# A change to a kernel

A Trainium2 kernel in raw Bass. Each change is traced through the code before it is run; then its result is given, and at the end why.

## The inputs

From the reference program:

~~~python
D_MODEL = 1024
BATCH = 1
SEQ = 256
DEPTH = 4
N_MIXERS = 3
HEAD_DIM = 64
PLE_DIM = 256
D_FF = 4 * D_MODEL
NORM_EPS = 1e-6
NEG_INF = -1e30
Q_BLOCK = 128
REL_BUCKETS = 32
REL_MAX_DIST = 128
REL_HEADS = D_MODEL // HEAD_DIM
DA_HEADS = D_MODEL // (2 * HEAD_DIM)
DA_IN = 3 * D_MODEL
NSA_HEADS = D_MODEL // HEAD_DIM
NSA_KV_GROUPS = 4
NSA_GROUP_SIZE = NSA_HEADS // NSA_KV_GROUPS
NSA_CMP_LEN = 32
NSA_CMP_STRIDE = 16
NSA_CMP_HIDDEN = 256
NSA_SEL_LEN = 64
NSA_TOP_N = 16
NSA_WINDOW = 512
NSA_Q_CHUNK = 64
NSA_FORCE_SCORE = 1e4
NSA_KV_DIM = NSA_KV_GROUPS * HEAD_DIM
NSA_IN = NSA_HEADS * HEAD_DIM + 6 * NSA_KV_DIM + 3 * NSA_HEADS
FOX_HEADS = D_MODEL // HEAD_DIM
FOX_IN = 3 * D_MODEL + FOX_HEADS
N_DA = (DEPTH + 2) // 3
N_NSA = (DEPTH + 1) // 3
N_FOX = DEPTH // 3
DEPTH_2 = 2
D_FF_2 = 2816
SSD_EXPAND = 2
SSD_D_INNER = SSD_EXPAND * D_MODEL
SSD_HEAD_DIM = 64
SSD_HEADS = SSD_D_INNER // SSD_HEAD_DIM
SSD_GROUPS = 4
SSD_HPG = SSD_HEADS // SSD_GROUPS
def setup_inputs(seed=0):
    out = dict(first_inputs(seed))
    for name, value in second_inputs(seed + 1).items():
        if name != "x":
            out[name + "_2"] = value
    return out
def setup_inputs(seed=0):
    import zlib
    import numpy as np
    out = dict(_drawn_inputs(seed))
    spreads = {}
    factors = {'da_subln': 2.905,
     'ln_ffn1_2': 8.0,
     'ln_mix_2': 7.162,
     'conv_b_2': 30.361,
     'd_skip_2': 28.112,
     'ssd_norm_2': 39.371,
     'q_lora_norm_2': 8.0,
     'kv_lora_norm_2': 8.0,
     'q_norm_2': 8.0,
     'k_norm_2': 8.0,
     'ln_ffn2_2': 8.0}
    for name, (base, spread) in spreads.items():
        noise = np.random.default_rng([zlib.crc32(name.encode()), seed]).standard_normal(out[name].shape)
        drawn = base * np.exp(spread * noise) if base else spread * noise
        out[name] = __import__('jax').numpy.asarray(drawn.astype(out[name].dtype))
    for name, factor in factors.items():
        out[name] = (out[name] * factor).astype(out[name].dtype)
    return out
~~~

## The kernel

This version passes the check below. Parts that the changes do not touch are left out, as marked.

~~~python
import math
from contextlib import ExitStack, contextmanager
import numpy as np
import concourse.bass as bass
from concourse import mybir
from concourse.alu_op_type import AluOpType as ALU
F32 = mybir.dt.float32
F32R = mybir.dt.float32r
I32 = mybir.dt.int32
ACT = mybir.ActivationFunctionType
AX = mybir.AxisListType
P = 128
D = 1024
S = 256
NT = S // P
DC = D // P
# ... lines 17 to 32 left out
        self.eng, self.n, self.per, self.i, self.last = eng, {}, {}, None, None
        self.m = 0
    def adds(self, s, k=1):
        self.n[s] = self.n.get(s, 0) + k
        self.last = s
        return k
    def skip(self, s, k=1):
        self.n[s] = self.n.get(s, 0) + k
# ... lines 41 to 45 left out
    def next(self, s, k=1):
        self.skip(s, k)
        return self.sofar(s)
# ... lines 49 to 111 left out
def build(nc, d, out, stop=None):
    ctx = ExitStack()
    with ctx:
        sb = lambda n, s, dt=F32: ctx.enter_context(nc.sbuf_tensor(n, s, dt))
        sem = lambda n: ctx.enter_context(nc.semaphore(n))
# ... lines 117 to 119 left out
        xT = sb("xT", [P, DC, S])
        yT = sb("yT", [P, DC, S])
        ahl = sb("ahl", [P, DC, 2, S], F32R)
        ah, al = ahl[:, :, 0, :], ahl[:, :, 1, :]
        ar = sb("ar", [P, 14336])
        ar_r = sb("ar_r", [P, 4096], F32R)
        ident = sb("ident", [P, P])
# ... lines 127 to 133 left out
        ps = ctx.enter_context(nc.psum_tensor("ps", [P, 8, 512], F32))
# ... lines 135 to 139 left out
        s_mm = sem("s_mm")
        s_md = sem("s_md")
        s_wd = sem("s_wd")
        s_in = sem("s_in")
# ... lines 144 to 146 left out
        s_gr = sem("s_gr")
# ... lines 148 to 150 left out
        s_gn = sem("s_gn")
# ... lines 152 to 156 left out
        s_a = sem("s_a")
# ... lines 158 to 169 left out
        s_oh = sem("s_oh")
        s_ol = sem("s_ol")
# ... lines 172 to 181 left out
        s_tp = sem("s_tp")
# ... lines 183 to 196 left out
        s_g = sem("s_g")
# ... lines 198 to 206 left out
        s_mix = sem("s_mix")
        s_mixp = sem("s_mixp")
        s_mixa = sem("s_mixa")
# ... lines 210 to 242 left out
        s_xt = sem("s_xt")
        s_fr = sem("s_fr")
        s_km = sem("s_km")
# ... lines 246 to 251 stand in the diff
        s_h0 = sem("s_h0")
        s_l0 = sem("s_l0")
        s_qv = sem("s_qv")
# ... lines 255 to 299 left out
        bank = lambda b: ps[:, b, :].rearrange("p (g t) -> p g t", g=2)
# ... lines 301 to 305 left out
        def load(E, parts, size, least=P * 8):
# ... lines 307 to 313 left out
            sizes.append(max(size, least))
            landed.append(E.n[s_raw[slot]])
        def sp_cols(E, w, cols, kc):
# ... lines 317 to 328 stand in the diff
        def act_hi_half(E, part):
            n, half = E.m, S * DC // 2
            E.eng.wait_ge(*((s_raw[n], landed[n]) if part else (s_rawh[n], 16)))
# ... lines 332 to 335 left out
        def dve_lo_half(E, part):
# ... lines 337 to 340 left out
            nc.vector.tensor_tensor(wl[:, n, c], raw[:, n, c], wh[:, n, c].bitcast(F32), ALU.subtract).then_inc(done, E.adds(done))
            E.m += part
        def sp_wide(E, w, cols, kc=DC):
# ... lines 344 to 365 left out
        def sp_glu(E, w13, w2, between=None):
# ... lines 367 to 371 left out
            for u in range(n):
# ... lines 373 to 375 left out
                if u == 4 and between is not None:
                    between(E)
# ... lines 378 to 387 left out
        def dve_lo(E):
            n = E.m
            if n >= len(sizes):
                return
            E.m += 1
            slot = n % NS
            E.eng.wait_ge(s_hi, n + 1)
            nc.vector.tensor_tensor(wl[:, slot, 0:sizes[n]], raw[:, slot, 0:sizes[n]], wh[:, slot, 0:sizes[n]].bitcast(F32), ALU.subtract).then_inc(s_lo, E.adds(s_lo))
# ... lines 396 to 407 left out
        def pe_T(E, xa, xb, b0, s, cols=S, kc=DC, k0=0, first=True, final=True, width=S, between=None):
# ... lines 409 to 430 left out
        def pe_wide(E, b0, s, between=None, at=DC - 1):
# ... lines 432 to 448 left out
        def dve_halves(E, b0, dst):
            E.eng.wait_ge(s_md, E.next(s_md))
            nc.vector.tensor_copy(dst, ps[:, b0:b0 + 2, S:]).then_inc(s_d, E.adds(s_d))
            E.eng.wait_ge(s_d, E.sofar(s_d))
            nc.vector.tensor_tensor(dst, ps[:, b0:b0 + 2, 0:S], dst, ALU.add).then_inc(s_hs, E.adds(s_hs))
            E.eng.wait_ge(s_hs, E.sofar(s_hs))
        def pe_pair(E, b0, s, after=None, xa=ah, xb=al, first=True, final=True, s2=None, high=True, highs=DC):
# ... lines 456 to 458 left out
            for k in range(DC):
                if k or not high:
                    E.eng.wait_ge(s_ol, E.next(s_ol))
# ... lines 462 to 467 left out
                else:
                    E.eng.wait_ge(s_oh, E.sofar(s_oh) + 1)
# ... lines 470 to 473 left out
                    E.eng.wait_ge(s_ol, E.next(s_ol))
# ... lines 475 to 479 left out
        def pe_rows(E, xa, xb, out, s, cols=512, kcs=(4, 4)):
# ... lines 481 to 492 left out
        def act_copy(E, dsts, b0):
            for n, dst in enumerate(dsts):
                E.eng.wait_ge(s_mm, E.next(s_mm))
                nc.scalar.activation(dst, bank(b0 + n) if len(dst.shape) == 3 else ps[:, b0 + n, :], ACT.Copy).then_inc(s_ev, E.adds(s_ev))
# ... lines 497 to 520 left out
        def pe_added_sums(E, b, s=s_qv):
# ... lines 522 to 525 left out
        def act_square(E, pair, src, s=s_sq):
            nc.scalar.activation(sq[:, 2 * pair:2 * pair + 2, :], src, ACT.Square).then_inc(s, E.adds(s))
        def act_std(E, nch, b):
            E.eng.wait_ge(s_ss, E.next(s_ss))
            nc.scalar.activation(std, ps[:, b, S:S + 2], ACT.Sqrt, scale=1.0 / (nch * P), bias=epsc).then_inc(s_std, E.adds(s_std))
        epsc = sm[:, 612:613]
# ... lines 532 to 542 left out
        def act_normed(E):
            for c in range(DC):
                E.eng.wait_ge(s_fr, E.next(s_fr))
                E.eng.wait_ge(s_un, E.next(s_un))
                nc.scalar.activation(ah[:, c, :], tn[:, c, :], ACT.Copy).then_inc(s_oh, E.adds(s_oh))
        def dve_normed(E, gcol):
            def low(c):
                E.eng.wait_ge(s_oh, E.next(s_oh))
                nc.vector.tensor_tensor(al[:, c, :], tn[:, c, :], ah[:, c, :].bitcast(F32), ALU.subtract).then_inc(s_ol, E.adds(s_ol))
# ... lines 552 to 557 left out
        def act_scaled(E, gcol, squares=True, his=(), chunks=range(DC), freed=False):
            for c in chunks:
# ... lines 560 to 565 left out
                if gcol is None:
                    nc.scalar.activation(ah[:, c, :], xT[:, c, :], ACT.Copy).then_inc(s_oh, E.adds(s_oh))
                else:
                    nc.scalar.activation(ah[:, c, :], xT[:, c, :], ACT.Copy, scale=gcol(c)).then_inc(s_oh, E.adds(s_oh))
                if squares and c % 2:
                    act_square(E, c // 2, xT[:, c - 1:c + 1, :], s_qd)
        def dve_scaled(E, gcol, c):
            E.eng.wait_ge(s_oh, E.next(s_oh))
            if gcol is None:
                nc.vector.tensor_tensor(al[:, c, :], xT[:, c, :], ah[:, c, :].bitcast(F32), ALU.subtract).then_inc(s_ol, E.adds(s_ol))
            else:
                nc.vector.scalar_tensor_tensor(out=al[:, c, :], in0=xT[:, c, :], scalar=gcol(c), in1=ah[:, c, :].bitcast(F32),
                                               op0=ALU.mult, op1=ALU.subtract).then_inc(s_ol, E.adds(s_ol))
        ssq = view(sm, 616, [P, NT, 2])
        def act_rows_post(E, gcol, squares, ahead):
# ... lines 581 to 585 left out
            def square(q, h):
                E.eng.wait_ge(s_mm, E.next(s_mm))
                nc.scalar.activation(sq[:, 4 * q + 2 * h:4 * q + 2 * h + 2, :], bank(4 + 2 * q + h), ACT.Square, accum_out=ssq[:, q, h:h + 1]).then_inc(s_yq, E.adds(s_yq))
            def part(q):
                E.eng.wait_ge(s_yq, E.sofar(s_yq))
                nc.scalar.activation(ssq[:, q, 0:1], ssq[:, q, 0:1], ACT.Identity, scale=1.0 / D, bias=epsc).then_inc(s_yh, E.adds(s_yh))
            def root(q):
                E.eng.wait_ge(s_yh, E.sofar(s_yh))
                E.eng.wait_ge(s_yq, E.sofar(s_yq))
                nc.scalar.activation(std[:, q:q + 1], ssq[:, q, 1:2], ACT.Sqrt, scale=1.0 / D, bias=ssq[:, q, 0:1]).then_inc(s_yd, E.adds(s_yd))
# ... lines 596 to 601 left out
            nc.scalar.activation(orow[:, 1, 0:512], ps[:, 6, :], ACT.Copy, scale=r2[:, 1:2]).then_inc(s_ywa, E.adds(s_ywa))
# ... lines 603 to 645 left out
        def pe_out_rows(E, blk, u, q, split=False):
# ... lines 647 to 649 left out
            if split:
# ... lines 651 to 654 left out
                E.eng.wait_ge(s_ol, E.next(s_ol, 2))
# ... lines 656 to 661 left out
        def pe_outs(E, late, added=None, us=range(4), split=()):
            for u in us:
                if u not in split:
                    E.eng.wait_ge(s_ol, E.next(s_ol, 2))
# ... lines 666 to 690 left out
        def pe_down(E, u, n, s, after=None):
# ... lines 692 to 704 left out
        def pe_down_rows(E, u, n, s, ring=4, glu=False):
# ... lines 706 to 799 left out
        def pe_embed(E, s, mid=None):
# ... lines 801 to 890 left out
        def pe_glu(E, s_up, final=False, high=True):
# ... lines 892 to 933 left out
        def act_glu(E, final=False):
# ... lines 935 to 995 left out
        def dve_added(E, scale, gcol=None, los=(0, 0, 0, 1), s=s_x, ready=s_md, b0=4):
# ... lines 997 to 1019 left out
        def pe_strip(E, kind, b, m, blk, s=s_mm):
# ... lines 1021 to 1030 left out
        def act_strip(E, kind, i, b, rooted="k", hi=True):
# ... lines 1032 to 1061 left out
        def pe_attention_strips(E, score, value, wide, evicted, scd, rooted="k", tail=None):
# ... lines 1063 to 1126 left out
        def pe_da_attention(E, score, evicted, scd, turned):
# ... lines 1128 to 1188 left out
            E.eng.wait_ge(s_ol, E.next(s_ol, 2))
# ... lines 1190 to 1201 left out
        def act_da_attention(E, first, gain, middle):
# ... lines 1203 to 1205 left out
            def square(j):
                E.eng.wait_ge(s_od, E.next(s_od))
                if E.seen(s_hn, 1):
                    E.eng.wait_ge(s_hn, E.sofar(s_hn, 1))
                for q in range(NT):
                    act = nc.scalar.activation(osq[:, j % 2, q, :], o4[:, q, j, :], ACT.Square, accum_out=hs[:, 8 * q + j:8 * q + j + 1])
                act.then_inc(s_hn, E.adds(s_hn))
# ... lines 1213 to 1290 left out
        def dve_scaled_scores(E, j, pt, kind, table):
# ... lines 1292 to 1294 left out
            for q, (a, b) in enumerate(COLS):
                w = b - a
                scale = 0.125 if kind == "fox" else r8[:, q:q + 1]
# ... lines 1298 to 1305 left out
        def act_attention(E, n, strips=None, rooted="k", deep=16, tail=None, first=None, early=(), before={}):
# ... lines 1307 to 1335 left out
        def dve_attention(E, n, kind, table, wide=64, strips=None, deep=16, tail=None, ahead=(), post={}):
# ... lines 1337 to 1362 left out
            for j in range(n):
# ... lines 1364 to 1381 left out
                else:
# ... lines 1383 to 1385 left out
                    for _ in range(min(lows, 1) if j + 2 != n else 0):
# ... lines 1387 to 1390 left out
                    for _ in range(lows - 1):
                        dve_lo(E)
            if tail is not None:
# ... lines 1394 to 1403 left out
        def pe_turn_bank(E, b, src):
            for c in (2 * b, 2 * b + 1):
                for q in range(NT):
                    o = ps[:, b, (c % 2) * S + q * P:(c % 2) * S + (q + 1) * P]
                    last = nc.tensor.transpose(o, src[:, q, c * P:(c + 1) * P], ident[:, :])
            last.then_inc(s_tp, E.adds(s_tp))
# ... lines 1410 to 1417 left out
        def act_turn(E, scale=1.0, oh=None, banks=range(4)):
            oh = ah if oh is None else oh
            for b in banks:
                E.eng.wait_ge(s_tp, E.next(s_tp))
                for c in (2 * b, 2 * b + 1):
                    sc = scale(c) if callable(scale) else scale
                    last = nc.scalar.activation(oh[:, c, :], bank(b)[:, c % 2, :], ACT.Copy, scale=sc)
                last.then_inc(s_uh, E.adds(s_uh))
        def dve_turn(E, scale=1.0, oh=None, ol=None, banks=range(4)):
            oh, ol = (ah, al) if oh is None else (oh, ol)
            for b in banks:
                E.eng.wait_ge(s_uh, E.next(s_uh))
                for c in (2 * b, 2 * b + 1):
                    sc = scale(c) if callable(scale) else scale
                    last = nc.vector.scalar_tensor_tensor(out=ol[:, c, :], in0=bank(b)[:, c % 2, :], scalar=sc, in1=oh[:, c, :].bitcast(F32),
                                                          op0=ALU.mult, op1=ALU.subtract)
                last.then_inc(s_ol, E.adds(s_ol, 2))
        xrow = orow
        grow = view(ar, 2048, [P, P])
        g2row = view(ar, 2176, [P, P])
# ... lines 1438 to 1445 left out
        packs, at = [], 0
        for name, n in (("da_subln", 2), ("ln_ffn1_2", 16), ("ln_mix_2", 16), ("ln_ffn2_2", 16), ("ssd_norm_2", 32),
                        ("q_lora_norm_2", 8), ("kv_lora_norm_2", 4), ("nsa_cmp_pe", 32)):
            G2[name] = at
            packs.append((name, at, n))
            at += n
        n2 = at
        flat = lambda ap: ap.rearrange({1: "a -> a", 2: "a b -> (a b)", 3: "a b c -> (a b c)", 4: "a b c d -> (a b c d)"}[len(ap.shape)])
        DA_L = [0, 3]
        n_in, n_gn, n_const = 32, 16 * len(packs), 16 * 8
        flip = view(ar, 10240, [P, P])
        bfc = view(sm, 126, [P, 1])
# ... lines 1458 to 1472 stand in the diff
            e.dma_start(lrow[:, :], flat(d["da_lambda"]).partition_broadcast(P)).then_inc(s_const, 16)
            e.dma_start(cinv[:, :], d["c_inv"]).then_inc(s_const, 16)
            e.dma_start(mask[:, :], d["c_mask"]).then_inc(s_const, 16)
            e.dma_start(bfc[0:H64, :], flat(d["fox_b_f"]).rearrange("(h a) -> h a", a=1)).then_inc(s_const, 16)
            e.dma_start(cmaskv[:, :, :], d["c_cmask"].rearrange("p (q n) -> p q n", q=NT)).then_inc(s_const, 16)
            for n, w2 in enumerate((cw2k, cw2v)):
# ... lines 1479 to 1484 stand in the diff
            e.dma_start(bias[:, :, :], bass.AP(scratch.tensor, 0, [[1, P], [512, H64], [1, S]])).then_inc(s_rows, 16)
        FLIPS = (0, 2, 3, 1), (0, 2, 3, 1)
        def pe_flip(E, half):
# ... lines 1488 to 1490 left out
            for i, b in enumerate(FLIPS[half]):
# ... lines 1492 to 1496 left out
                nc.tensor.matmul(ps[:, 2 + b, :], flip[:, :], bias[:, at:at + 2, :].rearrange("p h k -> p (h k)"), start=True, stop=True).then_inc(s_tp, E.adds(s_tp))
        def act_flip(E, half):
            for b in FLIPS[half]:
                at = 8 * half + 2 * b
                E.eng.wait_ge(s_tp, E.next(s_tp))
                last = nc.scalar.activation(bias[:, at:at + 2, :], bank(2 + b), ACT.Copy)
                if half == 0:
                    last.then_inc(s_fl, 1)
            if half:
# ... lines 1506 to 1530 stand in the diff
                E.eng.wait_ge(s_ol, E.next(s_ol))
                if k == 0:
                    E.eng.wait_ge(s_h0, 1)
                if k == 4:
                    E.eng.wait_ge(s_hi, 1)
                for m, c in enumerate(cols):
                    nc.tensor.matmul(bank(b0)[:, m, :], a[:, k, c], ah[:, k], start=m == 0 and k == 0, stop=False)
                    nc.tensor.matmul(bank(b0)[:, m, :], a[:, k, c], al[:, k], start=False, stop=False)
                if k == 0:
                    E.eng.wait_ge(s_l0, 1)
                if k == 4:
# ... lines 1542 to 1547 stand in the diff
        def pe_halves(E, b0, s):
            a, b = wv(wh, E.m, S, DC), wv(wl, E.m, S, DC)
            for k in range(DC):
                if k == 0:
# ... lines 1552 to 1554 left out
                for m in range(2):
                    c = slice(m * P, (m + 1) * P)
                    last = mm3(bank(b0)[:, m, :], a[:, k, c], b[:, k, c], ah[:, k], al[:, k], m == 0 and k == 0, m == 1 and k == DC - 1)
            n = E.m
# ... lines 1559 to 1585 stand in the diff
            nc.scalar.activation(g2[:, 0:n2], ps[:, 3, 0:n2], ACT.Copy)
            act_square(E, 3, xT[:, 6:8, :], s_qd)
            act_hi(E)
            act_std(E, DC, 3)
            act_hi(E)
        def act_lam(E):
            E.eng.wait_ge(s_mix, E.next(s_mix))
            nc.scalar.activation(lsum[:, :, :], lsum[:, :, :], ACT.Exp).then_inc(s_mixa, E.adds(s_mixa))
        def dve_start(E, gcol):
# ... lines 1595 to 1613 stand in the diff
            dve_lo(E)
        def dve_lam(E):
            E.eng.wait_ge(s_const, n_const)
# ... lines 1617 to 1619 left out
            nc.vector.tensor_reduce(lsum[:, :, :], lprod[:, :, :, :], AX.X, ALU.add).then_inc(s_mix, E.adds(s_mix))
        def dve_lam_end(E):
            E.eng.wait_ge(s_mixa, E.next(s_mixa, 2))
            for n, layer in enumerate(DA_L):
                nc.vector.tensor_scalar(lamn[:, n:n + 1], lsum[:, n, 1:2], lsum[:, n, 0:1], -LAM_INIT[layer], ALU.subtract, ALU.add).then_inc(s_d, E.adds(s_d))
                nc.vector.tensor_scalar(subl[:, n:n + 1], g2[:, n:n + 1], 1.0 - LAM_INIT[layer], None, ALU.mult).then_inc(s_d, E.adds(s_d))
        g1 = lambda layer, which: (lambda c: gT[:, (layer * 4 + which) * DC + c:(layer * 4 + which) * DC + c + 1])
        gg = lambda name, layer, n: (lambda c: g2[:, G2[name] + layer * n + c:G2[name] + layer * n + c + 1])
        def sp_qkv(E, w, between=None, narrow=None):
# ... lines 1629 to 1635 stand in the diff
                    if between is not None:
                        between(E)
                    if narrow is not None:
                        sp_cols(E, narrow, 16, 8)
        def pe_first(E, b, s=s_mm):
# ... lines 1641 to 1644 left out
        ready1 = view(sm, 651, [P, 1])
# ... lines 1646 to 1651 left out
            pe_strip(E, "v", b, 1, blk)
        def pe_da(E, layer):
            evicted, scd = evictions(E, "k"), E.n.get(s_scd, 0)
# ... lines 1655 to 1661 stand in the diff
                pe_pair(E, 0, s_mm, s2=s_km)
            pe_value_strip(E, 6)
            if layer:
                E.eng.wait_ge(s_st, E.next(s_st))
            if layer == 0:
# ... lines 1667 to 1672 left out
                E.eng.wait_ge(s_mixa, E.next(s_mixa, 2))
# ... lines 1674 to 1680 left out
            def turned(banks):
                for b in banks:
                    E.eng.wait_ge(s_mix, E.next(s_mix))
                    pe_turn_bank(E, b, orow)
            pe_da_attention(E, score, evicted, scd, turned)
            E.skip(s_mixa, 2)
        def act_da(E, layer):
            gain = lambda c: subl[:, layer // 3:layer // 3 + 1]
            def middle():
                act_subln(E, 0)
                act_exp_ready(E)
# ... lines 1692 to 1704 left out
            act_da_attention(E, lambda: act_hi(E), gain, middle)
        h3 = hs.rearrange("p (q j) -> p q j", q=NT)
        def act_exp_ready(E):
            nc.scalar.activation(ready1, epsc, ACT.Exp)
        def act_subln(E, half):
            E.eng.wait_ge(s_hn, E.sofar(s_hn))
            h = h3[:, :, 4 * half:4 * half + 4]
            nc.scalar.activation(h, h, ACT.Sqrt, scale=1.0 / P, bias=epsc).then_inc(s_mixa, E.adds(s_mixa))
            E.skip(s_mix, 2)
        def dve_subln(E, half):
            E.eng.wait_ge(s_mixa, E.next(s_mixa))
# ... lines 1716 to 1719 left out
            for b in (2 * half, 2 * half + 1):
                o, r = o4[:, :, 2 * b:2 * b + 2, :], h3[:, :, 2 * b:2 * b + 2]
                nc.vector.tensor_tensor(o, o, r.unsqueeze(3).to_broadcast([P, NT, 2, P]), ALU.mult).then_inc(s_mix, E.adds(s_mix))
# ... lines 1723 to 1762 left out
        def pe_fox_attention(E, score, evicted, scd):
# ... lines 1764 to 1813 left out
            E.eng.wait_ge(s_ol, E.next(s_ol, 2))
# ... lines 1815 to 1819 left out
            E.eng.wait_ge(s_ol, E.next(s_ol, 2))
# ... lines 1821 to 1832 left out
        def act_forget(E):
            act_hi(E)
            E.eng.wait_ge(s_mix, E.next(s_mix))
            nc.scalar.activation(fn[0:H64, :], fn[0:H64, :], ACT.Exp).then_inc(s_a, E.adds(s_a))
            E.eng.wait_ge(E.last, E.sofar(E.last))
            nc.scalar.activation(fn[0:H64, :], fn[0:H64, :], ACT.Ln, bias=1.0).then_inc(s_mixa, E.adds(s_mixa))
# ... lines 1839 to 1878 left out
        def dve_fox(E):
            nc.vector.tensor_tensor(fpk, ident[:, 0:16:2], ident[:, 32:48:2], ALU.add).then_inc(s_d, E.adds(s_d))
            for at in (65, 97):
                E.eng.wait_ge(s_d, E.sofar(s_d))
                nc.vector.tensor_tensor(fpk, fpk, ident[:, at:at + 16:2], ALU.add).then_inc(s_d, E.adds(s_d))
# ... lines 1884 to 1898 left out
            nc.vector.scalar_tensor_tensor(out=fn[h, :], in0=fx[h, :], scalar=-1.0, in1=fx[h, :], op0=ALU.mult, op1=ALU.min).then_inc(s_mix, E.adds(s_mix))
            dve_lo(E)
            E.eng.wait_ge(s_mixa, E.next(s_mixa))
            nc.vector.tensor_tensor(fm[h, :], fm[h, :], fn[h, :], ALU.subtract).then_inc(s_d, E.adds(s_d))
# ... lines 1903 to 1925 left out
            def low(c, n):
                E.eng.wait_ge(s_uh, E.next(s_uh))
                x = yT[:, c:c + 2, :] if n == 2 else bank(FOUT[c])[:, 0:1, :]
                nc.vector.tensor_tensor(al[:, c:c + n, :], x, ah[:, c:c + n, :].bitcast(F32), ALU.subtract).then_inc(s_ol, E.adds(s_ol, n))
# ... lines 1930 to 2163 left out
        def act_nsa(E):
# ... lines 2165 to 2206 left out
            def between(j):
                if j in (0, 4):
                    queries(j // 2 + 1)
                elif j == 1:
                    E.eng.wait_ge(s_gz, 1)
                    nc.scalar.activation(ge, gz, ACT.Exp, scale=-2.0 * math.sqrt(2.0 / math.pi)).then_inc(s_gx, 1)
                elif j == 5:
                    E.eng.wait_ge(s_kd, E.next(s_kd))
                    act_keys(E, 1, 7)
                elif j == 6:
                    E.eng.wait_ge(s_mm, E.next(s_mm))
                    act_values(E, vwin, 7)
                elif j == 9:
                    E.eng.wait_ge(s_cm, 1)
                    nc.scalar.activation(pc[:, :, :, 0:NCMP], pc[:, :, :, 0:NCMP], ACT.Exp).then_inc(s_cx, 1)
                elif j in (11, 14):
                    E.eng.wait_ge(s_ct, {11: 1, 14: 2}[j])
                    nc.scalar.activation(pcT, ps[:, 7, :].rearrange("p (g n) -> p g n", g=4), ACT.Copy).then_inc(s_cc, 1)
                if j < 7:
                    act_hi(E)
# ... lines 2227 to 2258 left out
        def dve_nsa(E):
# ... lines 2260 to 2304 left out
            def between(j):
                if j == 0:
                    E.eng.wait_ge(s_gu, 1)
                    step(nc.vector.tensor_tensor, gz, gu, gu, ALU.mult)
                    step(nc.vector.tensor_scalar, gz, gz, 0.044715, 1.0, ALU.mult, ALU.add)
                    nc.vector.tensor_tensor(gz, gz, gu, ALU.mult).then_inc(s_gz, 1)
                elif j == 1:
                    E.eng.wait_ge(s_gx, 1)
                    step(nc.vector.tensor_scalar, ge, ge, 1.0, None, ALU.add)
                    step(nc.vector.reciprocal, ge, ge)
                    nc.vector.tensor_tensor(ge, ge, gu, ALU.mult).then_inc(s_gg, 1)
                elif j == 3:
                    E.eng.wait_ge(s_cw, 1)
                    step(nc.vector.memset, kcT, 0.0)
                    for c in range(2):
                        half = slice(64 * c, 64 * c + 64)
                        nc.vector.tensor_copy(kcT[half, c, :], ps[half, 7, 0:60])
                    nc.vector.tensor_copy(vcs[0:NCMP], ps[0:NCMP, 7, S:].rearrange("p (g n) -> p g n", g=4)).then_inc(s_kv, 1)
                if j == 5:
                    dve_rooted(E, 7)
                if 0 < j < 8:
                    dve_lo(E)
                if j == 8:
                    E.eng.wait_ge(s_cs, NT)
                    E.eng.wait_ge(s_pz, 2)
                    for a in range(4):
                        q, h, n = a // 2, slice(8 * (a % 2), 8 * (a % 2) + 8), (7, NCMP)[a // 2]
                        last = nc.vector.scalar_tensor_tensor(out=pc[:, a, :, 0:n], in0=blocks[:, q, h, 0:n], scalar=r8[:, q:q + 1],
                                                              in1=bias[:, h, 159 - P * q::16], op0=ALU.mult, op1=ALU.add)
                    last.then_inc(s_d, E.adds(s_d))
                    E.eng.wait_ge(s_d, E.sofar(s_d))
                    step(nc.vector.tensor_reduce, cmx, p15, AX.X, ALU.max)
                    nc.vector.tensor_tensor(p15, p15, cmx.unsqueeze(3).to_broadcast([P, 4, 8, NCMP]), ALU.subtract).then_inc(s_cm, 1)
                elif j == 9:
                    E.eng.wait_ge(s_cx, 1)
                    step(nc.vector.tensor_reduce, csm, p15, AX.X, ALU.add)
                    nc.vector.reciprocal(csm, csm).then_inc(s_csr, 1)
                elif j in (13, 15):
                    added({13: 1, 15: 2}[j])
# ... lines 2344 to 2439 left out
        def pe_turnq(E, u):
            for i, b in enumerate(TB[u % 2]):
# ... lines 2442 to 2445 left out
                last.then_inc(s_tp, E.adds(s_tp))
        def act_turnq(E, layer, u):
# ... lines 2448 to 2450 left out
            for i, b in enumerate(TB[u % 2]):
                E.eng.wait_ge(s_tp, E.next(s_tp))
# ... lines 2453 to 2455 left out
        def dve_turnq(E, layer, u):
            norm = gg("ssd_norm_2", layer, 16)
            for i, b in enumerate(TB[u % 2]):
# ... lines 2459 to 2462 left out
                last.then_inc(s_ol, E.adds(s_ol, 2))
        def pe_ssd(E, layer):
            four, eight, dt = 4 * layer, 8 * layer, 9 * layer
            E.eng.wait_ge(s_small, E.next(s_small, n_small))
            nc.tensor.transpose(ps[:, 1, 0:120], crow[0:120, :], ident[0:120, 0:120]).then_inc(s_tp, E.adds(s_tp))
            cin0, xs0 = E.n.get(s_cin, 0), E.n.get(s_xs, 0)
            def x_rows(s):
                E.eng.wait_ge(s_mix, E.next(s_mix))
# ... lines 2471 to 2475 left out
                last.then_inc(s_tp, E.adds(s_tp))
# ... lines 2477 to 2513 left out
            for m in range(2):
                c = slice(m * P, (m + 1) * P)
                for k in range(DC):
                    if m == 0:
                        E.eng.wait_ge(s_ol, E.next(s_ol))
# ... lines 2519 to 2582 left out
            for u in range(4):
                for b in range(2):
# ... lines 2585 to 2588 left out
                    for k in range(4):
                        if b == 0:
                            E.eng.wait_ge(s_ol, E.next(s_ol))
# ... lines 2592 to 2610 left out
                if u == 2:
# ... lines 2612 to 2619 left out
                    last.then_inc(s_tp, E.adds(s_tp))
# ... lines 2621 to 2628 left out
        def act_ssd(E, layer):
            four, eight, dt = 4 * layer, 8 * layer, 9 * layer
            E.eng.wait_ge(s_tp, E.next(s_tp))
            nc.scalar.activation(cw[:, :], ps[:, 1, 0:120], ACT.Copy, scale=0.5).then_inc(s_mixa, E.adds(s_mixa))
            E.eng.wait_ge(s_mixa, E.sofar(s_mixa))
            def x_copy(s):
                E.eng.wait_ge(s_tp, E.next(s_tp))
# ... lines 2636 to 2640 left out
            for i in range(13):
                if i == 0:
                    act_hi(E)
                if i < 12:
# ... lines 2645 to 2651 left out
                    for c in range(2):
                        k = 2 * SEQ[i] + c
                        last = nc.scalar.activation(cout[:, i % 4, c, :], src[:, c, :], ACT.Identity, scale=cw[:, 72 + k:73 + k], bias=cw[:, 96 + k:97 + k])
# ... lines 2655 to 2670 left out
                if i == 2:
                    E.eng.wait_ge(s_dt, dt + 2)
                    nc.scalar.activation(dn[0:32, :], dn[0:32, :], ACT.Exp).then_inc(s_a, E.adds(s_a))
                    E.eng.wait_ge(s_a, E.sofar(s_a))
                    nc.scalar.activation(dn[0:32, :], dn[0:32, :], ACT.Ln, bias=1.0).then_inc(s_dt, 1)
                if i == 4:
                    E.eng.wait_ge(s_dt, dt + 4)
                    nc.scalar.activation(wsT[0:32, 0:P], acT[0:32, 0:P], ACT.Exp, scale=-1.0, bias=acT[0:32, P - 1:P])
# ... lines 2679 to 2693 left out
            E.skip(s_mix, 8)
# ... lines 2695 to 2697 left out
            def gate_z(q):
                E.eng.wait_ge(s_mm, E.next(s_mm))
                nc.scalar.activation(zt[:, q, :], ps[:, q, :], ACT.Tanh, scale=0.5).then_inc(s_zt, 1)
            def square(g, q):
                E.eng.wait_ge(s_gt, eight + 2 * g + q + 1)
                nc.scalar.activation(zt[:, q, :], xs[:, q, g, :], ACT.Square, accum_out=ssum[:, q, g:g + 1]).then_inc(s_s2, 1)
            x_copy(5)
            for g in range(4):
                if g:
                    exps(g, 0)
                    square(g - 1, 1)
# ... lines 2709 to 2717 left out
                    gate_z(1)
                    exps(0, 1)
                    x_copy(7)
# ... lines 2721 to 2731 stand in the diff
            nc.scalar.activation(gsum0[:, :, :], bank(4), ACT.Copy).then_inc(s_ev, E.adds(s_ev))
            act_hi(E)
            square(3, 1)
# ... lines 2735 to 2744 left out
            E.eng.wait_ge(s_tp, E.next(s_tp))
            nc.scalar.activation(krr[:, :, :], ps[:, 2, 0:P].rearrange("p (q n) -> p q n", q=NT), ACT.Copy).then_inc(s_ev, E.adds(s_ev))
            E.eng.wait_ge(s_ss, E.next(s_ss))
            nc.scalar.activation(nrm[:, 0:2], ps[:, 3, 0:2], ACT.Sqrt, scale=1.0 / 256, bias=epsc)
            nc.scalar.activation(nrm[:, 2:4], ps[:, 3, 2:4], ACT.Sqrt, scale=1.0 / 512, bias=epsc)
            E.eng.wait_ge(s_sr, layer + 1)
            nc.scalar.activation(nrm[:, 4:6], ssd2[:, :], ACT.Sqrt, scale=1.0 / 2048, bias=epsc).then_inc(s_std, E.adds(s_std))
# ... lines 2752 to 2758 left out
        def act_latent(E, nch, at, oh):
            for c in range(nch):
                E.eng.wait_ge(s_un, E.next(s_un))
                nc.scalar.activation(oh[:, c, :], tn[:, at + c, :], ACT.Copy).then_inc(s_oh, E.adds(s_oh))
        def dve_latent(E, src, gcol, r, nch, at, oh, ol):
            def low(c):
                E.eng.wait_ge(s_oh, E.next(s_oh))
                nc.vector.tensor_tensor(ol[:, c, :], tn[:, at + c, :], oh[:, c, :].bitcast(F32), ALU.subtract).then_inc(s_ol, E.adds(s_ol))
            for c in range(nch):
                nc.vector.scalar_tensor_tensor(out=tn[:, at + c, :], in0=src[:, c, :], scalar=gcol(c), in1=r, op0=ALU.mult, op1=ALU.mult).then_inc(s_un, E.adds(s_un))
                if c:
                    low(c - 1)
            low(nch - 1)
        XB = (5, 4, 5, 6, 5, 6, 5, 6)
        SEQ = (8, 9, 10, 11, 0, 1, 2, 3, 4, 5, 6, 7)
        def dve_ssd(E, layer):
# ... lines 2775 to 2786 left out
            E.eng.wait_ge(s_mixa, E.next(s_mixa))
            for i in range(13):
# ... lines 2789 to 2807 left out
                if i >= 1:
# ... lines 2809 to 2812 left out
                    if j < 8:
                        last.then_inc(s_mix, E.adds(s_mix))
# ... lines 2815 to 2831 left out
            def bounded(g, q):
                E.eng.wait_ge(s_dq, eight + 2 * g + q + 1)
                for n in range(2):
                    last = nc.vector.tensor_tensor(ee[:, q, 4 * n:4 * n + 4, :], ps[:, 3 + n, :].rearrange("p (h t) -> p h t", t=P),
                                                   reach[:, :].unsqueeze(1).to_broadcast([P, 4, P]), ALU.min)
                last.then_inc(s_mn, 1)
            def weighted(g, q):
                E.eng.wait_ge(s_ex, eight + 2 * g + q + 1)
                nc.vector.tensor_tensor(ee[:, q], ee[:, q], ps[:, 2, q * P:(q + 1) * P].unsqueeze(1).to_broadcast([P, 8, P]), ALU.mult).then_inc(s_eb, 1)
# ... lines 2841 to 2857 left out
            for g in range(4):
                bounded(g, 0)
                E.eng.wait_ge(s_xs, xs0 + 2 * g + 2)
# ... lines 2861 to 2870 stand in the diff
                    weighted(0, 0)
                    bounded(0, 1)
                    dve_lo(E)
                    skipped(0)
                    weighted(0, 1)
# ... lines 2876 to 2912 left out
            for _ in range(2):
# ... lines 2914 to 2944 left out
        def pe_mla(E, layer):
            kc, qc, eight = 5 * layer, 6 * layer, 8 * layer
            ev, sg = E.sofar(s_ev), E.sofar(s_sg)
            E.skip(s_oh, 6)
            E.eng.wait_ge(s_ol, E.next(s_ol, 2))
# ... lines 2950 to 2971 left out
            E.eng.wait_ge(s_ol, E.next(s_ol, 4))
# ... lines 2973 to 2975 left out
            for b in range(2):
# ... lines 2977 to 2980 left out
                last.then_inc(s_tp, E.adds(s_tp))
# ... lines 2982 to 2990 left out
            for b in range(4):
# ... lines 2992 to 2995 left out
                last.then_inc(s_tp, E.adds(s_tp))
# ... lines 2997 to 3002 left out
            for b, at in ((0, 3), (1, 6)):
# ... lines 3004 to 3007 left out
                last.then_inc(s_tp, E.adds(s_tp))
# ... lines 3009 to 3090 left out
        def act_mla(E, layer, gcol):
# ... lines 3092 to 3106 left out
            nc.scalar.activation(kn[:, :, :], kn[:, :, :], ACT.Sqrt, scale=1.0 / 192, bias=epsc).then_inc(s_kc, 1)
            for b in range(4):
# ... lines 3109 to 3112 left out
                nc.scalar.activation(ge1[:, b % 2], bank(b) if b else gsum0[:, :, :], ACT.Tanh, scale=0.5).then_inc(s_sg, E.adds(s_sg))
                for _ in range((0, 1, 0, 2)[b]):
                    act_hi(E)
            for b in range(2):
                E.eng.wait_ge(s_tp, E.next(s_tp))
# ... lines 3118 to 3123 left out
            for b in range(4):
                E.eng.wait_ge(s_tp, E.next(s_tp))
                nc.scalar.activation(qkn[:, 2 * b:2 * b + 2, 1, :], bank(4 + b), ACT.Copy, scale=gqk).then_inc(s_ev, E.adds(s_ev))
# ... lines 3127 to 3132 left out
            for b, at in ((0, 3), (1, 6)):
                E.eng.wait_ge(s_tp, E.next(s_tp))
# ... lines 3135 to 3137 left out
            def gate(b, turns=(), hi=True):
# ... lines 3139 to 3141 left out
                nc.scalar.activation(ge2[b][:, :, :], bank(7), ACT.Tanh, scale=0.5).then_inc(s_sg, E.adds(s_sg))
# ... lines 3143 to 3154 left out
            def turned(b):
                E.eng.wait_ge(s_tp, E.next(s_tp))
# ... lines 3157 to 3175 left out
            for c in range(DC):
# ... lines 3177 to 3179 left out
                nc.scalar.activation(bh[:, c, :], mg[:, c, :], ACT.Copy).then_inc(s_oh, E.adds(s_oh))
# ... lines 3181 to 3183 left out
        def dve_angles(E):
# ... lines 3185 to 3193 left out
            nc.vector.tensor_scalar(kr2, kr2, magic, None, ALU.subtract).then_inc(s_d, E.adds(s_d))
# ... lines 3195 to 3246 left out
        def dve_mla(E, layer, gcol):
# ... lines 3248 to 3320 left out
            def low(c):
                E.eng.wait_ge(s_oh, E.next(s_oh))
                nc.vector.tensor_tensor(bl[:, c, :], mg[:, c, :], bh[:, c, :].bitcast(F32), ALU.subtract).then_inc(s_ol, E.adds(s_ol))
# ... lines 3324 to 3424 left out
        def _(eng):
# ... lines 3426 to 3440 left out
        def _(eng):
# ... lines 3442 to 3454 left out
        def _(eng):
# ... lines 3456 to 3476 left out
        def _(eng):
# ... lines 3478 to 3498 left out
        def _(eng):
# ... lines 3500 to 3553 left out
~~~

## The check

Each version is built for the chip and then run in the instruction-level simulator with its race detector on. The run must end, and the outputs must be finite and agree with the reference within bounds. A version can fail by a data race, a semaphore race, a deadlock, NaN or inf, wrong values, a read of memory that it has not written, or a refusal by the build. The simulator fills memory that was never written with NaN and refuses most reads of bytes that still belong to an earlier tile.

## Change 1, to the kernel above

~~~diff
--- before.py
+++ after.py
@@ -246,6 +246,7 @@
         s_kd = sem("s_kd")
         s_ng = sem("s_ng")
         s_x0 = sem("s_x0")
+        s_in2 = sem("s_in2")
         s_xa = sem("s_xa")
         s_cr = sem("s_cr")
         s_rawh = [sem("s_rawh0"), sem("s_rawh1")]
@@ -317,12 +318,14 @@
             v, half = wv(raw, E.m % NS, cols, kc), kc // 2
             src = w.rearrange("(k p) n -> p k n", p=P)
             load(E, [(v[:, 0:half, :], src[:, 0:half, :]), (v[:, half:, :], src[:, half:, :])], cols * kc)
-        def sp_halved(E, w):
+        def sp_halved(E, w, middle=None):
             n = E.m
             E.m += 1
             v, half = wv(raw, n, S, DC), DC // 2
             src = w.rearrange("(k p) n -> p k n", p=P)
             E.eng.dma_start(v[:, 0:half, :], src[:, 0:half, :]).then_inc(s_rawh[n], 16)
+            if middle is not None:
+                middle(E)
             E.eng.dma_start(v[:, half:, :], src[:, half:, :]).then_inc(s_raw[n], E.adds(s_raw[n], 16))
             sizes.append(S * DC)
             landed.append(E.n[s_raw[n]])
@@ -1458,15 +1461,15 @@
         cmaskv = view(sm, 220, [P, NT, 16])
         cw2k, cw2v = view(sm, 256, [P, 2, 64]), view(sm, 384, [P, 2, 64])
         def sp_first(E):
-            E.eng.dma_start(xrow[:, :, :], d["x"][0].rearrange("(q p) n -> p q n", p=P)).then_inc(s_in, 16)
+            E.eng.dma_start(xrow[:, :, 0:512], d["x"][0].rearrange("(q p) n -> p q n", p=P)[:, :, 0:512]).then_inc(s_in, 16)
+        def sp_second_half(E):
+            E.eng.dma_start(xrow[:, :, 512:], d["x"][0].rearrange("(q p) n -> p q n", p=P)[:, :, 512:]).then_inc(s_in2, 16)
         def act_first(E):
             e = E.eng
+            e.dma_start(grow[:, :], flat(d["norm_g"]).rearrange("(r n) -> r n", n=P)).then_inc(s_gr, 16)
             e.dma_start(ident[:, :], d["c_ident"]).then_inc(s_in, 16)
-            e.dma_start(grow[:, :], flat(d["norm_g"]).rearrange("(r n) -> r n", n=P)).then_inc(s_gr, 16)
             e.dma_start(rel[0:NB, :], d["rel_bias"]).then_inc(s_cr, 16)
             e.dma_start(crev[0:NB + 1, :], d["c_rev"]).then_inc(s_cr, 16)
-            for name, at, n in packs:
-                e.dma_start(g2row[at:at + n, :], flat(d[name]).rearrange("(r n) -> r n", n=P)).then_inc(s_gn, 16)
         def sp_consts(E):
             e = E.eng
             e.dma_start(flip[:, :], d["c_flip"]).then_inc(s_const, 16)
@@ -1479,6 +1482,8 @@
                 e.dma_start(w2[:, :, :], d["nsa_cmp_w2"][0, n].rearrange("(k p) n -> p k n", p=P)).then_inc(s_const, 16)
         def pool_start(E):
             e = E.eng
+            for name, at, n in packs:
+                e.dma_start(g2row[at:at + n, :], flat(d[name]).rearrange("(r n) -> r n", n=P)).then_inc(s_gn, 16)
             e.wait_ge(s_mixa, 1)
             e.dma_start(scratch, brow[0:H64, :]).then_inc(s_scr, 16)
             e.wait_ge(s_scr, 16)
@@ -1506,25 +1511,31 @@
                 last.then_inc(s_mixa, E.adds(s_mixa))
         def pe_start(E):
             E.eng.wait_ge(s_g, E.next(s_g))
-            for _ in range(10):
+            for _ in range(7):
                 nc.tensor.matmul(ps[:, 1, 0:P], ones[:, :], ones[:, :], start=True, stop=True)
             E.eng.wait_ge(s_in, n_in)
-            for b in range(4):
-                for c in (2 * b, 2 * b + 1):
-                    for q in range(NT):
-                        o = ps[:, 4 + b, (c % 2) * S + q * P:(c % 2) * S + (q + 1) * P]
-                        last = nc.tensor.transpose(o, xrow[:, q, c * P:(c + 1) * P], ident[:, :])
-                last.then_inc(s_tp, E.adds(s_tp))
+            pe_x_chunks(E, 0)
             E.eng.wait_ge(s_gr, 16)
             nc.tensor.transpose(ps[:, 2, 0:P], grow[:, :], ident[:, :]).then_inc(s_tp, E.adds(s_tp))
+            pe_x_chunks(E, 1)
+            E.skip(s_mix)
+            E.skip(s_mixa)
+        def pe_x_chunks(E, b):
+            for c in (2 * b, 2 * b + 1):
+                for q in range(NT):
+                    o = ps[:, 4 + b, (c % 2) * S + q * P:(c % 2) * S + (q + 1) * P]
+                    last = nc.tensor.transpose(o, xrow[:, q, c * P:(c + 1) * P], ident[:, :])
+            last.then_inc(s_tp, E.adds(s_tp))
+        def pe_start_later(E):
             E.eng.wait_ge(s_cr, 32)
             nc.tensor.matmul(ps[0:H64, 1, :], rel[0:NB + 1, :], crev[0:NB + 1, :], start=True, stop=True).then_inc(s_tp, E.adds(s_tp))
-            E.skip(s_mix)
-            E.skip(s_mixa)
+            E.eng.wait_ge(s_in2, 16)
+            pe_x_chunks(E, 2)
+            pe_x_chunks(E, 3)
         def pe_gains(E):
             E.eng.wait_ge(s_gn, n_gn)
             nc.tensor.transpose(ps[:, 3, 0:n2], g2row[0:n2, :], ident[0:n2, 0:n2]).then_inc(s_tp, E.adds(s_tp))
-        def pe_chunks(E, b0, s):
+        def pe_chunks(E, b0, s, between):
             a, b = wv(wh, E.m, S, DC), wv(wl, E.m, S, DC)
             cols = [slice(m * P, (m + 1) * P) for m in range(2)]
             for k in range(DC):
@@ -1542,6 +1553,8 @@
                     E.eng.wait_ge(s_lo, 1)
                 for m, c in enumerate(cols):
                     last = nc.tensor.matmul(bank(b0)[:, m, :], b[:, k, c], ah[:, k], start=False, stop=m == 1 and k == DC - 1)
+                if k == 1:
+                    between(E)
             n = E.m
             E.m += 1
             ends(E, n, last, s)
@@ -1559,27 +1572,31 @@
             E.m += 1
             ends(E, n, last, s)
         def act_start(E, gcol):
+            E.eng.wait_ge(s_g, 1)
+            nc.scalar.activation(ready1, epsc, ACT.Copy)
             E.skip(s_tp)
-            E.eng.wait_ge(s_tp, E.next(s_tp))
-            nc.scalar.activation(xT[:, 2:4, :], bank(5), ACT.Copy).then_inc(s_xa, E.adds(s_xa))
-            E.skip(s_tp, 2)
             E.eng.wait_ge(s_tp, E.next(s_tp))
             nc.scalar.activation(gT[:, :], ps[:, 2, 0:P], ACT.Copy).then_inc(s_a, E.adds(s_a))
             E.eng.wait_ge(s_a, E.sofar(s_a))
-            E.eng.wait_ge(s_xa, 1)
-            def chunks(*cs):
-                for c in cs:
-                    E.eng.wait_ge(s_x0, (1, 1, 2, 3)[c // 2])
-                    nc.scalar.activation(ah[:, c, :], xT[:, c, :], ACT.Copy, scale=gcol(c)).then_inc(s_oh, E.adds(s_oh))
-            chunks(0, 1)
+            def chunks(b):
+                for c in range(2):
+                    nc.scalar.activation(ah[:, 2 * b + c, :], bank(4 + b)[:, c, :], ACT.Copy, scale=gcol(2 * b + c)).then_inc(s_oh, E.adds(s_oh))
+            chunks(0)
             act_hi_half(E, 0)
             E.eng.wait_ge(s_tp, E.next(s_tp))
+            chunks(1)
+            E.eng.wait_ge(s_tp, E.next(s_tp))
             nc.scalar.activation(brow[0:H64, :], ps[0:H64, 1, :], ACT.Copy).then_inc(s_mixa, E.adds(s_mixa))
-            chunks(2, 3)
             act_hi_half(E, 1)
-            chunks(4, 5, 6, 7)
+            for b in (2, 3):
+                E.eng.wait_ge(s_tp, E.next(s_tp))
+                chunks(b)
+            for b in (2, 3):
+                nc.scalar.activation(xT[:, 2 * b:2 * b + 2, :], bank(4 + b), ACT.Copy).then_inc(s_xa, E.adds(s_xa))
             act_hi_half(E, 0)
             act_hi_half(E, 1)
+            E.eng.wait_ge(s_x0, 2)
+            E.eng.wait_ge(s_xa, 2)
             for b in range(3):
                 act_square(E, b, xT[:, 2 * b:2 * b + 2, :], s_qd)
             E.eng.wait_ge(s_tp, E.next(s_tp))
@@ -1595,19 +1612,23 @@
             nc.vector.memset(ones[:, :], 1.0)
             nc.vector.memset(epsc, EPS)
             nc.vector.memset(rel[NB:NB + 1, :], 1.0).then_inc(s_g, E.adds(s_g))
-            for b in (0, 2, 3):
-                E.eng.wait_ge(s_tp, b + 1)
+            E.eng.wait_ge(s_a, 1)
+            def low(c):
+                E.eng.wait_ge(s_oh, E.next(s_oh))
+                nc.vector.scalar_tensor_tensor(out=al[:, c, :], in0=bank(4 + c // 2)[:, c % 2, :], scalar=gcol(c), in1=ah[:, c, :].bitcast(F32),
+                                               op0=ALU.mult, op1=ALU.subtract).then_inc(s_ol, E.adds(s_ol))
+            def kept(b):
                 nc.vector.tensor_copy(xT[:, 2 * b:2 * b + 2, :], bank(4 + b)).then_inc(s_x0, E.adds(s_x0))
-            E.eng.wait_ge(s_a, 1)
-            dve_scaled(E, gcol, 0)
-            dve_scaled(E, gcol, 1)
+            low(0)
+            low(1)
             dve_lo_half(E, 0)
-            E.eng.wait_ge(s_xa, 1)
-            dve_scaled(E, gcol, 2)
-            dve_scaled(E, gcol, 3)
+            low(2)
+            low(3)
             dve_lo_half(E, 1)
             for c in range(4, DC):
-                dve_scaled(E, gcol, c)
+                low(c)
+            kept(0)
+            kept(1)
             dve_lo_half(E, 0)
             dve_lo_half(E, 1)
             dve_last_squares(E)
@@ -1629,7 +1650,7 @@
             for n, (kind, i) in enumerate(FIRST + LATER):
                 at = 1024 * "qkv".index(kind) + S * i
                 if n < 2 and between is not None:
-                    sp_halved(E, w[:, at:at + S])
+                    sp_halved(E, w[:, at:at + S], None if n else sp_second_half)
                 else:
                     sp_cols(E, w[:, at:at + S], S, DC)
                 if n == 1:
@@ -1655,7 +1676,7 @@
             score = pe_scores_heads(lambda j: qk[:, j, 1, :])
             if layer == 0:
                 E.skip(s_oh, DC)
-                pe_chunks(E, 0, s_mm)
+                pe_chunks(E, 0, s_mm, pe_start_later)
                 pe_gains(E)
                 pe_halves(E, 1, s_km)
             else:
@@ -2721,11 +2742,11 @@
                 E.eng.wait_ge(s_sp, four + g + 1)
                 nc.scalar.activation(stt[:, :], ps[:, 7, :], ACT.Copy).then_inc(s_sv, 1)
                 act_hi(E)
-                square(g, 0)
                 E.eng.wait_ge(s_mm, E.next(s_mm))
                 src, dst = (bank(4), (ckT, cqT[:, 0:2], cqT[:, 2:4])[g]) if g < 3 else (ps[0:64, 4, 0:S], krT[0:64, :])
                 nc.scalar.activation(dst, src, ACT.Copy).then_inc(s_ev, E.adds(s_ev))
                 act_hi(E)
+                square(g, 0)
             act_turnq(E, layer, 0)
             act_turnq(E, layer, 1)
             E.eng.wait_ge(s_mm, E.next(s_mm))
@@ -2861,10 +2882,10 @@
                 if g:
                     gated(g - 1, 1)
                     inputs(g)
+                    dve_lo(E)
+                    weighted(g, 0)
+                    bounded(g, 1)
                     skipped(g)
-                    dve_lo(E)
-                    bounded(g, 1)
-                    weighted(g, 0)
                     weighted(g, 1)
                 else:
                     inputs(0)
~~~

### Trace

1. Hunks in order.
 - New semaphore `s_in2`.
 - `sp_halved` gains a `middle` callback between its two weight DMAs.
 - `sp_first` loads columns 0:512 of `xrow`; `sp_second_half` loads 512: and counts on `s_in2`. `act_first` issues `grow` before `ident`. The `g2row` loads move to `pool_start`.
 - `pe_start` issues 7 warm matmuls in bank 1, transposes for banks 4 and 5, and the `grow` transpose in bank 2. `pe_start_later` has the `crev` matmul (bank 1) and banks 6 and 7. `pe_chunks` calls it after k == 1.
 - `act_start` writes `ready1`, forms `ah` from banks 4..7, and copies banks 6 and 7 to `xT`.
 - `dve_start` forms `al` from the banks and copies banks 4 and 5 to `xT`.
 - `sp_qkv` and `pe_da` pass the callbacks.
 - In `act_ssd`, `square(g, 0)` moves after the eviction and the second `act_hi`. In `dve_ssd`, for g > 0, `weighted(g, 0)`, `bounded(g, 1)` and `skipped(g)` change order.

2. Counts of `s_tp` on PE. `pe_x_chunks(E, 0)` gives 1, the `grow` transpose 2, `pe_x_chunks(E, 1)` 3, the `crev` matmul 4, banks 6 and 7 give 5 and 6, and `pe_gains` 7. ACT does `E.skip(s_tp)` and then `E.next`: 2 for `gT` (bank 4 is ready at 1), 3 for bank 5, 4 for `brow`, 5 and 6 for `chunks(2)` and `chunks(3)`, 7 for `g2`. Each wait names the right producer and the total stays 7. One engine makes all the increments in order.

3. Inputs. `n_in` is 32: the first half of `xrow` plus `ident`, 16 each. Before `pe_x_chunks(E, 2)`, which reads columns 512:768, stands `wait_ge(s_in2, 16)`. The DMA is issued in the first `sp_halved` call (`None if n else sp_second_half`), so exactly once. Blocks 0 and 1 read columns 0:512 only. `g2row` still collects 16 per pack on `s_gn`, and PE waits for the full `n_gn`, so mixed completion order cannot meet that wait early. The pool queue issues these before `wait_ge(s_mixa, 1)`, so they depend on nothing.

4. Can the new callback deadlock? PE at k = 0 needs `s_ol` 1, `s_h0` 1 and `s_l0` 1. ACT reaches `chunks(0)` after `s_tp` 2, then runs `act_hi_half(E, 0)`, which needs a weight DMA already issued. DVE runs `low(0)`, `low(1)`, `dve_lo_half(E, 0)`. At k = 1 PE needs `s_ol` 2, then enters the callback, which needs only DMAs. ACT meanwhile does `chunks(1)` at `s_tp` 3, produced before `pe_chunks`, and waits for 4, the first increment of the callback. At k = 2 and 3 PE needs `s_ol` 3 and 4, from `low(2)` and `low(3)`, fed by `chunks(1)`. At k = 4 it needs `s_hi` 1, from `act_hi_half(E, 1)` after `brow`, and `s_lo` 1, from DVE after `low(3)`. It also needs `s_ol` 5, whose `s_oh` 5 needs `s_tp` 5, made in the callback. k = 7 needs `low(7)`, from `s_tp` 6. No cycle closes.

5. Does the callback disturb the open group in bank 0? Its writes go to banks 1, 6 and 7. The Trainium skill's PSUM page limits what a first matmul clears to its own bank and quadrants, so bank 0 keeps its bits.

6. Bank 1 reuse. `pe_halves(E, 1, s_km)` overwrites bank 1, which ACT reads for `brow`. PE has waited for `s_ol` 8 at k = 7, hence `s_oh` 8, and ACT issues `brow` before `chunks(2)`. Ordered. Before that, the warm matmuls and `crev` share PE.

7. Banks 4..7 are now read later: `kept(0)`, `kept(1)` on DVE after `low(7)`, and the ACT copies of banks 6 and 7 after `chunks(3)`. PE's `s_ol` 8 does not cover them. The next possible overwriter is `pe_value_strip(E, 6)`, after `pe_halves`, which uses the second weight's high and low parts. Those come from the last `act_hi_half` and `dve_lo_half` pairs, issued after the copies on their FIFO engines. The exact waits in `pe_halves` are partly left out, but that matmul cannot use the second weight without them.

8. Readers of `xT`. ACT now waits `s_x0` 2 and `s_xa` 2 before squaring; the increments are two on DVE and two on ACT. The body of `dve_last_squares` is left out; it follows both `kept` calls on DVE, and whether it touches chunks 4..7 is not shown.

9. Operand checks. `low(c)` has one PSUM tensor input, one SBUF input and a pointer scalar; `dve_turn` has the same form. DVE waits `s_a` 1 before `gcol`; ACT waits on the same count. `ready1` takes `epsc`, whose memset precedes the memset that raises `s_g` to 1, and ACT waits for 1. The values are unchanged: x times gain, rounded, and the remainder.

10. Is there a bank conflict between `chunks` and `low`? `s_oh` rises per chunk. With `s_oh` at 1, DVE reads bank 4 chunk 0 while ACT may read bank 4 chunk 1. Later, ACT copies bank 6 or 7 while DVE may still be in `low(4..7)`. The PSUM page counts reads against reads by ScalarE and VectorE in one bank and quadrant as a collision on silicon, so this is a real hazard on the chip. `act_turn` raises `s_uh` once per bank and avoids it. These are reads only: no data dependence is unordered. Writes by PE into those banks all precede by `s_tp`. Whether the simulator's detector reports two reads is not settled by the printed lines; this stays open and is the main risk.

11. SSD, DVE. For g = 1, `weighted(1, 0)` waits for `s_ex` eight + 3, from `exps(1, 0)`, which needs `bounded(1, 0)`, issued at the loop head. It no longer follows `bounded(1, 1)`, and nothing printed in `exps(g, 0)`'s place needs that. Group 0 already runs `weighted(0, 0)`, then `bounded(0, 1)`, with `skipped(0)` before `weighted(0, 1)`, and g = 3 takes the same path as g = 1. `s_mn` and `s_eb` keep their per-q order.

12. SSD, ACT. `square(g, 0)` reads `xs[:, 0, g, :]` and writes `zt[:, 0, :]`. It now follows the `s_mm` eviction. The next `exps(g + 1, 0)` still follows, and the same-engine scratch use stays in order. `s_s2` arrives a little later; its consumers are left out. The eviction no longer waits on `s_gt`, which loosens PE rather than tightening it.

13. Weighing. Counts, producers and the callback's dependence chain close. The riskiest new access is DVE's read of `bank(4 + c // 2)` beside ACT's. Against PE it is closed by `E.eng.wait_ge(s_oh, E.next(s_oh))`, behind ACT's `s_tp` wait; against ACT's own read nothing orders it. If a fault shows, a reported bank conflict there comes first. The forecast is a pass, with that reservation.

Verdict before the run: it passes the check (chance of passing: 64 in 100).

### Result

The version failed with a data race.

~~~text
PsumBankConflict: PSUM bank conflict (core 0): DVE READ(ps) and the earlier Activation READ(ps) both use PSUM bank 4, partitions 0-31, and nothing orders them: the earlier instruction is Activation instruction #8 and engine DVE is only synchronized with Activation instructions through #7.
Prior Instruction I-20939 : ACT Activation out=[dt.float32r@ahl_set+512:[[4096, 128], [1, 256]]] in=[dt.float32@ps_set+2304:[[4096, 128], [1, 256]], 0, dt.float32@gT_set+1:[[128, 128], [1, 1]], 0] func=ActivationFunctionType.Copy  update:S[s_oh]++1
Current Instruction I-24632 : DVE TensorScalarPtr wait:S[s_oh]>=1 out=[dt.float32r@ahl_set+256:[[4096, 128], [1, 256]]] in=[dt.float32@ps_set+2048:[[4096, 128], [1, 256]], dt.float32@gT_set:[[128, 128], [1, 1]], dt.float32@ahl_set:[[4096, 128], [1, 256]]] op0=AluOpType.mult reverse0=False op1=AluOpType.subtract reverse1=False apply_transpose=False is_tensor_scalar_addr=False is_scalar_tensor_tensor=True is_tensor_tensor_scan=False negate_second_output=False  update:S[s_ol]++1
~~~

## Trying a fix

Step 10 found it: `low(0)` on DVE, synchronized with Activation only through #7, reads bank 4 at `s_oh` 1 while Activation #8 reads chunk 1. Repair needs each bank's reads separated: DVE waits for both chunks, and ACT's copies of banks 6 and 7 wait for `s_ol` 6 and 8.

~~~diff
--- before.py
+++ after.py
@@ -1593,4 +1593,5 @@
                 chunks(b)
             for b in (2, 3):
+                E.eng.wait_ge(s_ol, 2 * b + 2)
                 nc.scalar.activation(xT[:, 2 * b:2 * b + 2, :], bank(4 + b), ACT.Copy).then_inc(s_xa, E.adds(s_xa))
             act_hi_half(E, 0)
@@ -1615,5 +1616,6 @@
             E.eng.wait_ge(s_a, 1)
             def low(c):
-                E.eng.wait_ge(s_oh, E.next(s_oh))
+                E.skip(s_oh)
+                E.eng.wait_ge(s_oh, 2 * (c // 2) + 2)
                 nc.vector.scalar_tensor_tensor(out=al[:, c, :], in0=bank(4 + c // 2)[:, c % 2, :], scalar=gcol(c), in1=ah[:, c, :].bitcast(F32),
                                                op0=ALU.mult, op1=ALU.subtract).then_inc(s_ol, E.adds(s_ol))
~~~

DVE enters a bank only after both ACT chunks, at `s_oh` 2, 4, 6 or 8, and ACT returns to banks 6 and 7 only after `low(5)` and `low(7)`. Everything those lows need stands earlier on ACT, so no cycle forms; `E.skip` keeps DVE's count at 8. The likeliest remaining fault is one that the first hid, perhaps in the reordered SSD part, whose lines are partly left out. A pass is more likely than not. Chance of passing: 72 in 100.

The patched version passed the check.

The run confirms the cure: in `act_start` and `dve_start` no read of banks 4 to 7 by one engine now overlaps the other's (the patched version was not run on a chip). Every part of the change stays; `low` on one chunk loses its overlap with ACT's read of the other chunk in that bank, and ACT's copies of banks 6 and 7 now wait for the lows on their banks. The try's argument that no cycle forms rests partly on left-out waits in `dve_lo_half`; that the run ended is what shows it. Neither added wait, nor the SSD reordering, was tested alone.

## Why change 1 failed

The rule is in the message and in the Trainium skill's PSUM page: ScalarE and VectorE on one bank and quadrant at the same time collide, read against read included, even at different columns.

Before the change each of banks 4 to 7 had one evacuating reader, DVE for 4, 6 and 7 and ACT for 5. `ah` and `al` were then formed from `xT` in SBUF, behind `s_x0` and `s_xa`.

A chip would be exposed too: per that page overlapping reads raise `PSUM_COLLISION` and mostly return wrong data. Whether these two overlap in time was not run.

The trace in hindsight. Step 10 found the exact pair, even the case "With `s_oh` at 1", and called it a real hazard. It then left open whether the detector reports two reads, and step 13 forecast a pass. The text of the check does not say whether two unordered reads of one bank count as a race; the result shows that they do. The PSUM page already includes reads against reads, so the forecast should have leaned to a failure. The per-chunk `.then_inc(s_oh, E.adds(s_oh))` and `E.next(s_oh)` decided it.

Step 10's other hazard, ACT's `xT` copies of banks 6 and 7 beside `low(4..7)`, was not ordered by any printed wait either. No run shows it by itself; the patched version orders that pair through `s_ol`.

Step 7 argued bank reuse partly through waits in `pe_halves` that are left out.

To carry over. When a change makes ScalarE and VectorE both access a PSUM bank on the same 32-partition quadrant, check that a semaphore orders every pair of their accesses there, whichever engine comes first, whatever columns they touch; a count raised after one chunk does not cover the next chunk of the bank, and an unordered pair of reads is already a fault.
